# A change to a kernel

A Trainium2 kernel in raw Bass. Each change is traced through the code before it is run; then its result is given, and at the end why.

## The inputs

From the reference program:

~~~python
D_MODEL = 1024
BATCH = 1
SEQ = 1024
DEPTH = 1
GRID_W = 64
CTX_LEN = 256
A_HEAD_DIM = 64
A_HEADS = D_MODEL // A_HEAD_DIM
A_WIDTH = A_HEADS * A_HEAD_DIM
A_DECAY_LORA = 64
A_ICLR_LORA = 64
A_CONV = 3
R_QK_DIM = 256
R_HEADS = D_MODEL // R_QK_DIM
R_V_DIM = 2 * R_QK_DIM
R_QK_WIDTH = R_HEADS * R_QK_DIM
R_V_WIDTH = R_HEADS * R_V_DIM
R_CHUNK = 128
ROPE_BASE = 10000.0
NORM_EPS = 1e-6
A_GN_EPS = 64e-5
R_GN_EPS = 1e-5
L2_EPS = 1e-12
IN_SIZES = (3 * A_WIDTH, A_WIDTH, 2 * A_DECAY_LORA, 2 * A_ICLR_LORA,
            R_QK_WIDTH, R_QK_WIDTH, R_V_WIDTH, R_V_WIDTH, D_MODEL, D_MODEL)
N_IN = sum(IN_SIZES)
_first_inputs = first_inputs
_narrow_inputs = first_inputs
MIX_WIDTH = D_MODEL
ATTN_HEADS = 4
QK_HEAD_DIM = 64
V_HEAD_DIM = 2 * QK_HEAD_DIM
ATTN_WIDTH = ATTN_HEADS * V_HEAD_DIM
QK_WIDTH = ATTN_HEADS * 2 * QK_HEAD_DIM
ROT_DIM = QK_HEAD_DIM // 4
ROPE_THETA = 500000.0
QBLOCK = 128
RNN_WIDTH = MIX_WIDTH - ATTN_WIDTH
RNN_HEADS = 8
RNN_CONV_WIDTH = 4
def setup_inputs(seed=0):
    out = dict(first_inputs(seed))
    for name, value in second_inputs(seed + 1).items():
        if name != "x":
            out[name + "_2"] = value
    return out
def setup_inputs(seed=0):
    import zlib
    import numpy as np
    out = dict(_drawn_inputs(seed))
    spreads = {}
    factors = {}
    for name, (base, spread) in spreads.items():
        noise = np.random.default_rng([zlib.crc32(name.encode()), seed]).standard_normal(out[name].shape)
        drawn = base * np.exp(spread * noise) if base else spread * noise
        out[name] = jnp.asarray(drawn.astype(out[name].dtype))
    for name, factor in factors.items():
        out[name] = (out[name] * factor).astype(out[name].dtype)
    return out
~~~

## The kernel

This version passes the check below. Parts that the changes do not touch are left out, as marked.

~~~python
from contextlib import ExitStack
import numpy as np
import concourse.bass as bass
from concourse import mybir
F32 = mybir.dt.float32
F32R = mybir.dt.float32r
I32 = mybir.dt.int32
ALU = mybir.AluOpType
ACT = mybir.ActivationFunctionType
AX = mybir.AxisListType
P = 128
D = 1024
T = 1024
# ... lines 14 to 21 left out
PARAMS = [("norm_w", 8), ("ada_b", 24), ("c", 8), ("c_ctx", 8), ("conv_r", 24), ("conv_k", 24), ("conv_v", 24),
          ("w0", 16), ("a0", 16), ("k_k", 8), ("k_a", 8), ("r_k", 8), ("a_ln_w", 8), ("a_ln_b", 8),
          ("r_ln_w", 16), ("r_ln_b", 16), ("final_w", 8),
          ("norm1_w", 8), ("q_w", 1), ("k_w", 1), ("lam", 4), ("subln", 1), ("conv_rnn_w", 16), ("conv_rnn_b", 4),
          ("b_a", 4), ("b_x", 4), ("lru", 4), ("rnn_w", 4), ("norm2_w", 8), ("conv_f_w", 144), ("conv_f_b", 48),
          ("r_decay", 8)]
COL = {}
_n = 0
for _name, _w in PARAMS:
    COL[_name] = _n
# ... lines 32 to 34 left out
class Steps:
    def __init__(self, eng, sem, it=0, per=0, base=0):
        self.eng, self.sem, self.it, self.per, self.base, self.n = eng, sem, it, per, base, 0
    def done(self, ins):
        self.n += 1
        ins.then_inc(self.sem, 1)
        return ins
    def wait(self, back=0):
        self.eng.wait_ge(self.sem, self.it * self.per + (self.base + self.n - back))
def rep(ap, n):
    return ap.unsqueeze(1).to_broadcast([ap.shape[0], n, ap.shape[1]])
def loop(eng, rounds, body):
    if rounds == 1:
        body(0)
    else:
        with eng.Fori(0, rounds) as i:
            body(i)
class Ring:
    def __init__(self, nc, ctx):
        self.nc, self.uses = nc, 0
        sem = lambda n: ctx.enter_context(nc.semaphore(n))
# ... lines 56 to 69 left out
    def load(self, eng, src, i, per, l, split=False):
        if split:
            eng.wait_ge(self.cut, i * per + (self.split_base + l + 1))
        else:
            eng.wait_ge(self.free, i * per + (self.base - self.split_base + l + 1))
        b = (self.base + l) % NBUF
        eng.dma_start(self.buf[:, b], src).then_inc(self.full[b], 16)
    def landed(self, eng, i, per, l):
        n = self.base + l
        eng.wait_ge(self.full[n % NBUF], i * (16 * per // NBUF) + 16 * (n // NBUF + 1))
# ... lines 80 to 90 left out
    def split_first(self, eng, scalar):
# ... lines 92 to 94 left out
        if scalar:
            self.landed(eng, 0, 0, 0)
            self.nc.scalar.activation(hi, raw, ACT.Copy).then_inc(self.hi_done, 1)
        else:
            eng.wait_ge(self.hi_done, n + 1)
# ... lines 100 to 105 left out
        done = self.hi_part if k != self.order[-1] else self.hi_done
# ... lines 107 to 151 left out
def norm_inputs(nc, G, ring, xT, ada_w, w_first, u, uhl):
    MS, MT, CA, SP, SQ = 16, 24, 2 * HALF, TA // 2, TA // 4
    with ExitStack() as ctx:
        sb = lambda n, s: ctx.enter_context(nc.sbuf_tensor(n, s, F32))
        sem = lambda n: ctx.enter_context(nc.semaphore(n))
        par, ones, mod, eps, cst = G["par"], G["ones"], G["mod"], G["eps"], G["cst"]
# ... lines 158 to 172 left out
        conds = par[:, COL["c"]:COL["c"] + 16].rearrange("p (a b) -> p a b", a=2)
        with nc.Block() as block:
# ... lines 175 to 247 left out
            def _(dve):
# ... lines 249 to 260 left out
                b0, w0 = COL["ada_b"], COL["norm_w"]
# ... lines 262 to 300 left out
def project(nc, G, ring, u, uhl, w_in, w_rv, w_lora, proj, v_tok, X):
# ... lines 302 to 338 left out
    with ExitStack() as ctx:
        sb = lambda n, s: ctx.enter_context(nc.sbuf_tensor("pr_" + n, s, F32))
        sem = lambda n: ctx.enter_context(nc.semaphore("pr_" + n))
        par, epsv, cst = G["par"], G["eps"], G["cst"]
        K = lambda n: cst[:, CST[n] * P:(CST[n] + 1) * P]
        PC = lambda n, i: par[:, COL[n] + i:COL[n] + i + 1]
# ... lines 345 to 355 left out
        by = lambda t: t.rearrange("p (a b) -> p a b", b=P)
# ... lines 357 to 374 left out
        was = lambda e, eng, n, q: M[e].wait(eng, 0, f"{n}.{q}")
# ... lines 376 to 378 left out
        with nc.Block() as block:
            @block.sync
            def _(sp):
                def load(l):
                    ring.load(sp, w_in[l] if l < NF else w_rv[l - NF], 0, 0, l, split=True)
                def store(j):
                    l, m, c, w = jobs[j]
                    sp.wait_ge(taken[who[j]], nth[j])
                    if l < NF:
                        dst = proj[tile_of(j), :, c:c + w]
                    else:
                        dst = v_tok[(l - NF) // 2, m * P:(m + 1) * P, (l - NF) % 2 * CH:((l - NF) % 2 + 1) * CH]
                    sp.dma_start(dst, stage[:, j % NS, 0:w]).then_inc(stored[j % NS], 16)
# ... lines 392 to 429 left out
                for j in range(NJ + 1):
                    if j < NJ and first[jobs[j][0]] == j and jobs[j][0] + 2 < NF + NV:
                        load(jobs[j][0] + 2)
                    if j and kinds[j - 1] != "lora":
                        store(j - 1)
# ... lines 435 to 621 left out
            def _(dve):
# ... lines 623 to 643 left out
                def tap(n, e, k, name):
                    i, part = UNITS[n]
                    w = PARTS[part][1]
                    dst = {"k": k_, "v": v_, "r": r_}[e][:, 0:w]
                    ins = V.scalar_tensor_tensor(dst, raw[part][:, "kvr".index(e), k:k + w], PC(f"conv_{e}", i + 8 * k), dst, ALU.mult, ALU.add)
                    did("dve", ins, n, name)
# ... lines 650 to 681 left out
                def portion(n, p):
# ... lines 683 to 685 left out
                    if p == 1:
                        was("act", dve, n, "tk")
                        tap(n, "k", 1, "ck1")
                        was("dve", dve, n, "ck1")
                        tap(n, "k", 2, "ck")
                        was("act", dve, n, "tv")
                        tap(n, "v", 1, "cv1")
                        was("dve", dve, n, "cv1")
                        tap(n, "v", 2, "cv")
                    elif p == 2 and x_part:
                        was("act", dve, n, "tr")
                        tap(n, "r", 1, "cr1")
                        was("dve", dve, n, "cr1")
                        tap(n, "r", 2, "cr")
# ... lines 700 to 729 left out
                a, b = COL["r_k"], COL["r_ln_b"] + 16
# ... lines 731 to 734 left out
                for y, q in ((0, "w0"), (1, "a0")):
                    V.tensor_scalar(der[:, y], par[:, COL[q]:COL[q] + 16], 0.5, None, ALU.mult).then_inc(der_ready, 1)
                V.tensor_scalar(der[:, 2, 0:8], par[:, COL["k_a"]:COL["k_a"] + 8], 0.5, None, ALU.mult).then_inc(der_ready, 1)
                V.tensor_scalar(der[:, 2, 8:16], par[:, COL["k_a"]:COL["k_a"] + 8], -0.5, 1.0, ALU.mult, ALU.add).then_inc(der_ready, 1)
                V.tensor_scalar(der[:, 3, 0:8], par[:, COL["k_a"]:COL["k_a"] + 8], -1.0, 2.0, ALU.mult, ALU.add).then_inc(der_ready, 1)
# ... lines 740 to 747 left out
class Marks:
    def __init__(self, nc, ctx, name, names):
        self.sem = ctx.enter_context(nc.semaphore(name)) if ctx is not None else nc.alloc_semaphore(name)
# ... lines 751 to 758 left out
    def done(self, ins, name):
        assert self.names[self.n % len(self.names)] == name, (self.names[self.n % len(self.names)], name)
        self.n += 1
        ins.then_inc(self.sem, 1)
    def wait(self, eng, i, name):
        eng.wait_ge(self.sem, i * len(self.names) + self.at[name])
# ... lines 765 to 784 left out
def rwkv(nc, G, proj, Xd, oa, v_tok, rope):
    with nc.cleanup_on_exit(), ExitStack() as ctx:
        sb = lambda n, s, d=F32: ctx.enter_context(nc.sbuf_tensor("b_" + n, s, d))
        sem = lambda n: nc.alloc_semaphore("b_" + n)
        cst, par = G["cst"], G["par"]
        K = lambda n: cst[:, CST[n] * P:(CST[n] + 1) * P]
        PC = lambda n, i: par[:, COL[n] + i:COL[n] + i + 1]
# ... lines 792 to 796 left out
        Vv = [even["V"], sb("V", [P, TA])[:]]
# ... lines 798 to 855 left out
        before = lambda i, n: (i, n - 1) if n else (i - 1, 4)
        after = lambda i, n: ((i, n + 1) if n < 4 else (i + 1, 0)) if (i, n) != UNITS_B[-1] else None
# ... lines 858 to 862 left out
        with nc.Block() as block:
            @block.sync
            def _(sp):
# ... lines 866 to 888 left out
                def store(i):
                    pool_t.wait(sp, i, "o4")
                    sp.dma_start(oa[i], o[i % 2][:]).then_inc(stored, 16)
# ... lines 892 to 900 left out
                for i in range(HP):
# ... lines 902 to 905 left out
                    for n in range(1, 5):
# ... lines 907 to 911 left out
                        if n == 3 and i:
                            store(i - 1)
# ... lines 914 to 1302 left out
                    dve_t.done(V.tensor_tensor(t, t, osq[:], ALU.mult), "on")
# ... lines 1304 to 1437 left out
def retention(nc, G, ring, proj, v_tok, rope, oa, orr, w_next):
    NH = R_HEADS
    BWD = [9, 8, 7, 6, 5, 4, 3, 2, 1]
    with nc.cleanup_on_exit(), ExitStack() as ctx:
        sb = lambda n, s: ctx.enter_context(nc.sbuf_tensor("c_" + n, s, F32))
        sem = lambda n: nc.alloc_semaphore("c_" + n)
        cst, par, epsv = G["cst"], G["par"], G["eps"]
# ... lines 1445 to 1455 left out
        on = sb("on", [P, 2, HALF])
        og = sb("og", [P, 2, 4, P])
        gr = sb("gr", [P, 2, 4, HALF])
        sm = sb("sm", [P, 2, P])
# ... lines 1460 to 1472 left out
        s_done, sm_done, o_done, added, bn_done, ba_done, root, rec, nm_done, on_done, tr_done, og_done, out_done, stored = (
            sem(n) for n in ("s", "sm", "o", "add", "bn", "ba", "root", "rec", "nm", "on", "tr", "og", "out", "stored"))
# ... lines 1475 to 1481 left out
        with nc.Block() as block:
# ... lines 1483 to 1536 left out
            def _(act):
                A = nc.scalar.activation
                A(lg[:].rearrange("p a b -> p (a b)"), par[:, COL["r_decay"]:COL["r_decay"] + 8], ACT.Exp).then_inc(lg_exp, 1)
# ... lines 1540 to 1562 left out
                def feature(i, t):
# ... lines 1564 to 1566 left out
                    for f in range(4):
                        c = 4 * i + f
                        ins = A(og[:, t % 2, f], ps[:, 6, f * P:(f + 1) * P], ACT.Identity,
                                scale=par[:, COL["r_ln_w"] + c:COL["r_ln_w"] + c + 1], bias=par[:, COL["r_ln_b"] + c:COL["r_ln_b"] + c + 1])
# ... lines 1571 to 1600 left out
            def _(pe):
# ... lines 1602 to 1662 left out
                def o(i, t):
# ... lines 1664 to 1671 left out
                    mmul(dst, sm[:, t % 2], v[t], start=True, stop=False)
# ... lines 1673 to 1710 left out
            def _(dve):
# ... lines 1712 to 1772 left out
                def scored(i, t):
# ... lines 1774 to 1777 left out
                    V.tensor_tensor(sm[:, t % 2], ps[:, 2 + t % 2, 0:P], DT[:, i], ALU.mult).then_inc(sm_done, 1)
# ... lines 1779 to 1789 left out
                def invert(i, t):
                    dve.wait_ge(root, at(i, t))
                    V.reciprocal(rs[:, t % 2:t % 2 + 1], rs[:, t % 2:t % 2 + 1]).then_inc(rec, 1)
# ... lines 1793 to 1834 left out
class Cut:
# ... lines 1836 to 1843 left out
    def wait(self, eng, tiles):
        eng.wait_ge(self.lo_ready, self.base + tiles)
HK = 4
A_HEADS = 4
RT = 4
LRU_PAD = 3
# ... lines 1850 to 1863 left out
def mix(nc, G, ring, oa, orr, w_a, w_r, w_o, gates, xT, w2, w_v2, a1, qk, v, xg, x2, rope, table, mask, mask_dram):
# ... lines 1865 to 1867 left out
    with ExitStack() as ctx:
        sem = lambda n: ctx.enter_context(nc.semaphore(f"mx_{n}"))
        sb = lambda n, s, d=F32: ctx.enter_context(nc.sbuf_tensor(f"mx_{n}", s, d))
        par, mod, ones, epsv = G["par"], G["mod"], G["ones"], G["eps"]
# ... lines 1872 to 1878 left out
        xr = xg[:, 0:RT * (LRU_PAD + T)].rearrange("p (k t) -> p k t", k=RT)
        gr = xg[:, RT * (LRU_PAD + T):].rearrange("p (k t) -> p k t", k=RT)
# ... lines 1881 to 1902 left out
        place = lambda j: (qk[:, j // 2] if j < 16 else xr[:, j // 2 - 8, LRU_PAD:] if j < 24 else gr[:, j // 2 - 12])[:, (j % 2) * HALF:(j % 2 + 1) * HALF]
        weight = lambda p: w_a[2 * p:2 * p + 2] if p < 2 else w_r[2 * (p - 2):2 * (p - 2) + 2] if p < MP else w_o[2 * (p - MP):2 * (p - MP) + 2]
        gate_part = {1: 0, MP - 1: 1}
        with nc.Block() as block:
# ... lines 1907 to 1923 left out
            def _(pool):
# ... lines 1925 to 1933 left out
                for k in range(KT):
# ... lines 1935 to 1940 left out
                    if k == 3:
                        pool.wait_ge(stored, 16 * KT)
                        nc.gpsimd.memset(xr[:, :, 0:LRU_PAD], 0.0).then_inc(padded, 1)
                pool.wait_ge(padded, 1)
                pool.wait_ge(table_in, 32)
            def source(eng, p, k):
                n = HK * p + k
                if p >= MP:
                    if eng is not None:
                        eng.wait_ge(gated, KT + n - HK * MP + 1)
                    return merged[:, n - HK * MP]
                if eng is not None:
                    eng.wait_ge(raw_in[n % 2], 16 * (n // 2 + 1))
# ... lines 1954 to 2121 left out
            def _(dve):
# ... lines 2123 to 2128 left out
                def turn_head(k, last):
                    x = qk[:, k]
                    if not last:
                        dve.wait_ge(h_root, k + 1)
                        dve.wait_ge(cleared, 2)
                        w = qw[:] if k < 4 else par[:, COL["k_w"]:COL["k_w"] + 1]
# ... lines 2135 to 2145 left out
                f0, n0 = COL["final_w"], COL["norm1_w"]
# ... lines 2147 to 2160 left out
                            if p:
                                dve.wait_ge(taken, j - 15)
                            if p == MP and m == 0 and h == 0:
                                dve.wait_ge(init_in, 16 * KT)
                            if p in (0, 2):
                                ins = V.tensor_copy(dst[:, m, cols], ps[:, j % NB])
                            elif p < MP:
                                ins = V.tensor_tensor(dst[:, m, cols], ps[:, j % NB], dst[:, m, cols], ALU.add)
                            else:
                                ins = V.scalar_tensor_tensor(dst[:, m, cols], ps[:, j % NB], mod[:, 16 + m, 0:1], dst[:, m, cols], ALU.mult, ALU.add)
                            ins.then_inc(taken, 1)
                        if p in gate_part:
                            n = KT * gate_part[p] + m
                            dve.wait_ge(sg_in[n % 2], 16 * (n // 2 + 1))
                            dve.wait_ge(taken, j + 1)
                            ins = V.tensor_tensor(dst[:, m], dst[:, m], sg[:, n % 2], ALU.mult)
                            if gate_part[p]:
                                ins.then_inc(mul, 1)
                                dve.wait_ge(mul, m + 1)
                                ins = V.tensor_tensor(merged[:, m], merged[:, m], dst[:, m], ALU.add)
                            ins.then_inc(gated, 1)
                        if m % 4 == 0:
                            ring.split_lo(dve, 2 * p + m // 4 + 1)
                        if p < LAST:
                            if m % 2 == 0:
                                lo(p + 1, m // 2)
                        else:
                            weigh(m)
                            if m:
                                lo_y(m - 1)
                lo_y(KT - 1)
                ring.split_lo(dve, 2 * RP + 1)
                dve.wait_ge(root, 3)
                dve.wait_ge(spread, 2)
                for h in range(2):
                    cols = slice(h * HALF, (h + 1) * HALF)
                    ins = V.scalar_tensor_tensor(s_row[:, cols], ps[:, 6 + h], 1.0 / D, r_row[:, cols], ALU.mult, ALU.mult)
                ins.then_inc(stat, 1)
                dve.wait_ge(stat, 1)
                V.tensor_tensor(s_row, s_row, r_row, ALU.mult).then_inc(stat, 1)
                dve.wait_ge(root, 5)
                V.tensor_tensor(s_row, s_row, r_row, ALU.mult).then_inc(s_ready, 1)
                dve.wait_ge(s_ready, 1)
                for j in range(32):
                    if j == 16:
                        dve.wait_ge(stored, 16 * KT)
                    dve.wait_ge(made, N1 + j + 1)
                    V.tensor_tensor(place(j), ps[:, (N1 + j) % NB], s_row[:, (j % 2) * HALF:(j % 2 + 1) * HALF], ALU.mult).then_inc(taken, 1)
                    if j and j % 4 == 0:
                        ring.split_lo(dve, 2 * RP + j // 4 + 1)
                    if 6 <= j < 10:
                        for k in (2 * j - 12, 2 * j - 11):
                            V.scalar_tensor_tensor(other[:, k], other[:, k], par[:, f0 + k:f0 + k + 1], r_row, ALU.mult, ALU.mult).then_inc(x2_ready, 1)
                    if j == 5:
                        V.memset(swap, 0.0).then_inc(cleared, 1)
                        V.tensor_scalar(qw[:], par[:, COL["q_w"]:COL["q_w"] + 1], -(64 ** -0.5), None, ALU.mult).then_inc(cleared, 1)
                    if j == 8:
                        dve.wait_ge(spread, 3)
                        V.tensor_copy(tk[:], ps[:, 7, 0:8]).then_inc(stat, 1)
                    if 12 <= j < 28:
                        turn_head((j - 12) // 2, j % 2)
                ring.split_lo(dve, 2 * RP + 9)
                dve.wait_ge(h_done, KT)
                dve.wait_ge(taken, N1 + 32)
        cut.base += HK * RP + KT
        ring.end(2 * RP + 10, split=True)
def heads_kept(ring):
    return ring.buf[:, (ring.base + 1) % NBUF].rearrange("p k c -> p (k c)").rearrange("p (a t) -> p a t", a=2)
def attend(nc, G, ring, qk, v, mask, w_a, w_x, xr, gr, cat, w_next):
    LAM0 = 0.8 - 0.6
    with nc.cleanup_on_exit(), ExitStack() as ctx:
# ... lines 2232 to 2238 stand in the diff
        id_r, mask_r = sb("id_r", [P, P], F32R), sb("mask_r", [P, P], F32R)
        raw, sq = sb("raw", [P, 2, 8, P]), sb("sq", [P, 8, P])
        ms, fac, sub_w = sb("ms", [P, 8]), sb("fac", [P, 8]), sb("sub_w", [P, 1])
        out = heads_kept(ring)
# ... lines 2243 to 2249 stand in the diff
        K = lambda n: G["cst"][:, CST[n] * P:(CST[n] + 1) * P]
        units = [(h, t) for h in range(A_HEADS) for t in range(T // P)]
        NU = len(units)
        lam_s, lam_e, scores, nb_ready, exp_ready, diff, turned, aT_ready, made, taken, lstep, rounded = (
            sem(m) for m in ("lam_s", "lam_e", "scores", "nb", "exp", "diff", "turned", "aT", "made", "taken", "lstep", "rounded"))
        squared, meaned, log_ready, root, scaled, flipped, head_out = (
            sem(m) for m in ("sq", "mean", "log", "root", "scaled", "flipped", "out"))
        w_in, e_ready, l_ready, hb_ready, cstep, conv = (sem(m) for m in ("w", "e", "l", "hb", "cstep", "conv"))
        gate_a, gate_x, th_a, th_x, ex, ex2, tn, u_ready, m_ready, rt, scan, y_ready = (
            sem(m) for m in ("gate_a", "gate_x", "th_a", "th_x", "ex", "ex2", "tn", "u", "m", "rt", "scan", "y"))
        y_stored, head_stored = ([sem(f"{n}{b}") for b in range(2)] for n in ("y_stored", "stored"))
        S = ps[:, 0:4].rearrange("p (c b) f -> p c (b f)", c=2)
        TR = ps[:, 4:6].rearrange("p a f -> p (a f)")
        warm = ctx.enter_context(nc.sbuf_tensor("at_warm", [P, 1], F32))
        flat_at = lambda h, x: ps[:, 4 + x] if h + 1 == A_HEADS else ps[:, 1 + 2 * x]
        with nc.Block() as block:
            @block.sync
            def _(sp):
                sp.dma_start(wg[:, 0], w_a).then_inc(w_in, 16)
                sp.dma_start(wg[:, 1], w_x).then_inc(w_in, 16)
                ring.load(sp, w_next[0], 0, 0, 0, split=True)
                for k in range(RT):
                    sp.wait_ge(y_ready, k + 1)
                    sp.dma_start(cat[:, 4 + k], y[:, k % 2]).then_inc(y_stored[k % 2], 16)
                for b in range(2):
# ... lines 2275 to 2283 stand in the diff
            def _(pe):
                pe.wait_ge(lstep, 1)
                nc.tensor.matmul(ps[:, 7, 0:2], K("heads64"), lp[:], start=True, stop=True).then_inc(lam_s, 1)
                pe.wait_ge(rounded, 2)
                def sc(n):
                    h, t = units[n]
                    w = (t + 1) * P
                    if n >= 1:
                        pe.wait_ge(exp_ready, 2 * n)
                    if t == 4:
                        pe.wait_ge(th_x, h + 1)
                    for b in range(0, w, HALF):
                        for c in range(2):
                            r = slice(64 * c, 64 * c + 64)
                            nc.tensor.matmul(S[:, c, b:min(w, b + HALF)], qk[r, h, t * P:(t + 1) * P],
                                             qk[r, 4 + h, b:min(w, b + HALF)], start=True, stop=b + HALF < w)
                    for c in range(2):
                        nc.tensor.matmul(S[:, c, t * P:w], id_r[:], mask_r[:], start=False, stop=True).then_inc(scores, 1)
                def tr(n):
                    h, t = units[n]
                    pe.wait_ge(diff, n + 1)
                    if n >= 1:
                        pe.wait_ge(aT_ready, n)
                    for b in range(t + 1):
                        mm = nc.tensor.transpose(TR[:, b * P:(b + 1) * P], p[:, n % 2, 0, b * P:(b + 1) * P], K("ident"))
                    mm.then_inc(turned, 1)
                def av(n):
                    h, t = units[n]
                    pe.wait_ge(aT_ready, n + 1)
                    if n >= 2:
                        pe.wait_ge(taken, n - 1)
                    else:
                        pe.wait_ge(lam_e, 1)
                    for b in range(t + 1):
                        mm = nc.tensor.matmul(ps[:, 6 + n % 2, 0:P], aT[:, n % 2, b], v[:, b, h * P:(h + 1) * P], start=b == 0, stop=b == t)
                    mm.then_inc(made, 1)
                def gates(k, x):
                    if x == 0:
                        pe.wait_ge(conv, k + 1)
                        if k >= 2:
                            pe.wait_ge(head_out, k - 1)
                        if k == 0:
                            pe.wait_ge(w_in, 32)
                        else:
                            pe.wait_ge(exp_ready, 16 * k)
                    else:
                        pe.wait_ge(th_a, k + 1)
                    for half in range(2):
                        mm = nc.tensor.matmul(ps[:, 1 + 2 * half], wg[:, x, k], xc[k % 2][:, half * HALF:(half + 1) * HALF], start=True, stop=True)
                    mm.then_inc(gate_x if x else gate_a, 1)
                def flip(h):
                    pe.wait_ge(scaled, h + 1)
                    for t in range(8):
                        mm = nc.tensor.transpose(flat_at(h, t // 4)[:, t % 4 * P:(t % 4 + 1) * P], raw[:, h % 2, t], K("ident"))
                    mm.then_inc(flipped, 1)
                for n in range(NU):
                    h, t = units[n]
                    sc(n)
                    if t == 1:
                        gates(h, 0)
                    if t == 2:
                        gates(h, 1)
# ... lines 2346 to 2357 stand in the diff
                flip(A_HEADS - 1)
            @block.scalar
            def _(act):
                A = nc.scalar.activation
                act.wait_ge(lam_s, 1)
                A(lam[:, 0:2], ps[:, 7, 0:2], ACT.Exp).then_inc(lam_e, 1)
                act.wait_ge(hb_ready, 1)
                A(l0[:, 1], l0[:, 0], ACT.Exp, scale=-1.0).then_inc(e_ready, 1)
                act.wait_ge(e_ready, 1)
# ... lines 2367 to 2378 stand in the diff
                    if n >= 2:
                        act.wait_ge(made, n - 1)
                    A(aT[:, n % 2].rearrange("p a b -> p (a b)")[:, 0:w], TR[:, 0:w], ACT.Copy).then_inc(aT_ready, 1)
                def take(n):
                    h, t = units[n]
                    act.wait_ge(made, n + 1)
                    if t == 0 and h >= 2:
                        act.wait_ge(flipped, h - 1)
                    A(raw[:, h % 2, t], ps[:, 6 + n % 2, 0:P], ACT.Copy).then_inc(taken, 1)
                def square(h):
                    act.wait_ge(taken, 8 * h + 8)
                    if h:
                        act.wait_ge(meaned, h)
                    A(sq[:], raw[:, h % 2], ACT.Square).then_inc(squared, 1)
                def norm(h):
                    act.wait_ge(meaned, h + 1)
                    A(fac[:], ms[:], ACT.Ln, bias=G["eps"][:, 0:1]).then_inc(log_ready, 1)
                    act.wait_ge(log_ready, h + 1)
                    A(fac[:], fac[:], ACT.Exp, scale=-0.5).then_inc(root, 1)
                def end(h):
                    act.wait_ge(flipped, h + 1)
                    if h >= 2:
                        act.wait_ge(head_stored[h % 2], 16 * (h // 2))
                    A(out[:, h % 2, 0:HALF], flat_at(h, 0), ACT.Copy, scale=sub_w[:])
                    A(out[:, h % 2, HALF:T], flat_at(h, 1), ACT.Copy, scale=sub_w[:]).then_inc(head_out, 1)
                def open_a(k):
                    act.wait_ge(gate_a, k + 1)
                    if k:
                        act.wait_ge(tn, k)
                    A(ra[:, 0:HALF], ps[:, 1], ACT.Tanh, scale=0.5, bias=hb[:, 0, k:k + 1])
                    A(ra[:, HALF:T], ps[:, 3], ACT.Tanh, scale=0.5, bias=hb[:, 0, k:k + 1]).then_inc(th_a, 1)
                def open_x(k):
                    act.wait_ge(gate_x, k + 1)
                    if k:
                        act.wait_ge(scan, k)
                    A(ix[:, 0:HALF], ps[:, 1], ACT.Tanh, scale=0.5, bias=hb[:, 1, k:k + 1])
                    A(ix[:, HALF:T], ps[:, 3], ACT.Tanh, scale=0.5, bias=hb[:, 1, k:k + 1]).then_inc(th_x, 1)
                def decay(k):
                    act.wait_ge(th_a, k + 1)
                    if k:
                        act.wait_ge(scan, k)
                    A(aa[:], ra[:], ACT.Exp, scale=hb[:, 2, k:k + 1], bias=hb[:, 2, k:k + 1]).then_inc(ex, 1)
                def decay2(k):
                    if k:
                        act.wait_ge(m_ready, k)
                    A(a2[:], ra[:], ACT.Exp, scale=hb[:, 3, k:k + 1], bias=hb[:, 3, k:k + 1]).then_inc(ex2, 1)
                def bend(k):
                    if k:
                        act.wait_ge(u_ready, 2 * k)
                    A(tt[:], ra[:], ACT.Tanh, scale=l1[:, k:k + 1], bias=l1[:, k:k + 1]).then_inc(tn, 1)
                def rise(k):
                    act.wait_ge(m_ready, k + 1)
                    A(tt[:], tt[:], ACT.Sqrt, scale=0.25).then_inc(rt, 1)
                for n in range(NU):
                    h, t = units[n]
                    exp(n, 0)
                    exp(n, 1)
                    if n >= 1:
                        turn_out(n - 1)
                    if n >= 2:
                        take(n - 2)
                    if t == 0 and h >= 2:
                        end(h - 2)
                    if t == 1:
                        open_a(h)
                        if h:
                            square(h - 1)
                    if t == 2:
                        open_x(h)
                        decay(h)
                    if t == 3:
                        decay2(h)
                        bend(h)
                    if t == 4 and h:
                        norm(h - 1)
                    if t == 5:
                        rise(h)
                A(warm[:], G["eps"][:, 0:1], ACT.Ln)
                turn_out(NU - 1)
                take(NU - 2)
                take(NU - 1)
                square(A_HEADS - 1)
                end(A_HEADS - 2)
                norm(A_HEADS - 1)
                end(A_HEADS - 1)
            @block.vector
            def _(dve):
                V = nc.vector
                c0 = COL["lam"]
                s = Steps(dve, lstep)
                s.done(V.tensor_tensor(lp[:], par[:, c0:c0 + 4:2], par[:, c0 + 1:c0 + 4:2], ALU.mult))
                V.tensor_copy(id_r[:], K("ident")).then_inc(rounded, 1)
                V.tensor_copy(mask_r[:], mask).then_inc(rounded, 1)
                lru = par[:, COL["lru"]:COL["lru"] + RT]
                s.done(V.tensor_scalar(l1[:], lru, -1.0, None, ALU.mult))
                s.done(V.tensor_scalar(hb[:, 0], par[:, COL["b_a"]:COL["b_a"] + RT], 0.5, None, ALU.mult))
                s.done(V.tensor_scalar(hb[:, 1], par[:, COL["b_x"]:COL["b_x"] + RT], 0.5, None, ALU.mult))
                s.done(V.tensor_scalar(sub_w[:], par[:, COL["subln"]:COL["subln"] + 1], 1.0 - LAM0, None, ALU.mult))
                s.wait()
                V.tensor_tensor(l0[:, 0], l1[:], lru, ALU.max).then_inc(hb_ready, 1)
                s.done(V.tensor_scalar(l1[:], l1[:], 0.0, None, ALU.max))
                dve.wait_ge(lam_e, 1)
                s.done(V.tensor_tensor(lam[:, 2:3], lam[:, 1:2], lam[:, 0:1], ALU.subtract))
                s.wait()
                s.done(V.tensor_scalar(lam[:, 3:4], lam[:, 2:3], -LAM0, None, ALU.add))
                dve.wait_ge(l_ready, 1)
                s.done(V.tensor_tensor(l1[:], l1[:], l0[:, 1], ALU.add))
                s.wait()
                s.done(V.tensor_scalar(hb[:, 2], l1[:], -4.0, None, ALU.mult))
                s.done(V.tensor_scalar(hb[:, 3], l1[:], -8.0, None, ALU.mult))
                s.done(V.tensor_scalar(l1[:], l1[:], 4.0, None, ALU.mult))
                s.wait()
                dve.nop().then_inc(hb_ready, 1)
                def peak(n, c):
                    w = (units[n][1] + 1) * P
                    dve.wait_ge(scores, 2 * n + c + 1)
                    if n >= 2 and c == 0:
                        dve.wait_ge(exp_ready, 2 * n - 2)
                    V.tensor_reduce(nb[:, n % 2, c:c + 1], S[:, c, 0:w], AX.X, ALU.min).then_inc(nb_ready, 1)
                def soft(n):
                    h, t = units[n]
# ... lines 2500 to 2517 stand in the diff
                    V.scalar_tensor_tensor(ms[:], ms[:], 1.0 / P, r0[:, h % 2], ALU.mult, ALU.mult).then_inc(meaned, 1)
                def scale(h):
                    dve.wait_ge(root, h + 1)
# ... lines 2521 to 2533 stand in the diff
                        V.scalar_tensor_tensor(x[:], xr[:, k, j:j + T], wc, x[:], ALU.mult, ALU.add).then_inc(conv if j == 3 else cstep, 1)
                def admit(k):
                    dve.wait_ge(th_x, k + 1)
                    dve.wait_ge(conv, k + 1)
                    V.scalar_tensor_tensor(ix[:], ix[:], 1.0, xc[k % 2][:], ALU.add, ALU.mult).then_inc(u_ready, 1)
                def spare(k):
                    dve.wait_ge(tn, k + 1)
                    dve.wait_ge(ex2, k + 1)
                    V.scalar_tensor_tensor(tt[:], a2[:], 1.0, tt[:], ALU.add, ALU.mult).then_inc(m_ready, 1)
                def enter(k):
                    dve.wait_ge(rt, k + 1)
                    dve.wait_ge(u_ready, 2 * k + 1)
                    V.tensor_tensor(ix[:], ix[:], tt[:], ALU.mult).then_inc(u_ready, 1)
                def run(k):
                    dve.wait_ge(u_ready, 2 * k + 2)
                    dve.wait_ge(ex, k + 1)
                    V.tensor_tensor_scan(xc[k % 2][:], aa[:], ix[:], 0.0, ALU.mult, ALU.add).then_inc(scan, 1)
                def leave(k):
                    dve.wait_ge(scan, k + 1)
                    if k >= 2:
                        dve.wait_ge(y_stored[k % 2], 16 * (k // 2))
                    V.tensor_tensor(y[:, k % 2], xc[k % 2][:], gr[:, k], ALU.mult).then_inc(y_ready, 1)
                for n in range(NU):
                    h, t = units[n]
                    if n >= 1:
                        soft(n - 1)
                    peak(n, 0)
# ... lines 2561 to 2567 stand in the diff
                        admit(h)
                    if t == 4:
                        spare(h)
                    if t == 5 and h:
                        scale(h - 1)
                    if t == 6:
                        enter(h)
                    if t == 7:
# ... lines 2576 to 2583 stand in the diff
                scale(A_HEADS - 1)
                dve.wait_ge(y_ready, RT)
FT = 24
PADF = 2
def out_up(nc, G, ring, cat, w_o, x2, w_up, w_down, xb, ff, out):
    NB, RP, DP = 6, 2, FT // HK
    LAST = RP - 1
    N_UP = 2 * FT
    NS = HK * RP + KT
    with ExitStack() as ctx:
        sem = lambda n: ctx.enter_context(nc.semaphore(f"ou_{n}"))
        sb = lambda n, s, d=F32: ctx.enter_context(nc.sbuf_tensor(f"ou_{n}", s, d))
        par, epsv = G["par"], G["eps"]
        ident = G["cst"][:, CST["ident"] * P:(CST["ident"] + 1) * P]
        raw = G["area"](4096, 2, T)
        kept, ORDER = heads_kept(ring), [2, 3, 0, 1]
        a0, ext = sb("a0", [P, 2, HK, T], F32R), sb("ext", [P, 2, HK, T], F32R)
        s_row, side = G["area"](4096 + 2 * T, T), G["area"](4096 + 3 * T, T)
        sq, sums, r_sums, part = raw, raw[:, 0, 0:HALF], side[:, 0:HALF], side[:, HALF:T]
        raw_in = [sem("in0"), sem("in1")]
        init_in, made, taken = sem("init"), sem("made"), sem("taken")
        squared, summed, root, spread, s_ready = (sem(n) for n in ("sq", "summed", "root", "spread", "s_row"))
        r_sq, r_summed, r_root, r_spread, r_ready, step2 = (sem(n) for n in ("r_sq", "r_summed", "r_root", "r_spread", "r_row", "step2"))
        up_made, up_taken, padded, step, convolved, gelu, done = (
            sem(m) for m in ("up_made", "up_taken", "padded", "step", "convolved", "gelu", "done"))
        stored = [sem("stored0"), sem("stored1")]
        d_in, d_made, d_taken, d_stored = [sem("d_in0"), sem("d_in1")], sem("d_made"), sem("d_taken"), sem("d_stored")
        ps = ctx.enter_context(nc.psum_tensor("ou_ps", [P, 8, HALF], F32))
        cut = G["cut"]
        ring.place(ctx, split=True, buf=False)
        ring.in_parts(ORDER)
        with ExitStack() as early:
            a1 = early.enter_context(nc.sbuf_tensor("ou_a1", [P, 2, HK, T], F32R))
        a = [a0, a1]
        up_in, gc, vc = sb("up_in", [P, 2, PADF + T]), sb("gc", [P, 2, T]), sb("vc", [P, 2, T])
        hp = lambda x, k: a[0][:, x, k] if k < HK else ext[:, x, k - HK]
        n2, rw = COL["norm2_w"], COL["rnn_w"]
        two = lambda n: ps[:, 2 * ((n + 1) % 3):2 * ((n + 1) % 3) + 2].rearrange("p a b -> p (a b)")
        with nc.Block() as block:
            @block.sync
            def _(sp):
                for k in range(2):
                    sp.dma_start(raw[:, k % 2], cat[:, k]).then_inc(raw_in[k % 2], 16)
                sp.dma_start(xb[:], x2).then_inc(init_in, 16)
                cut.wait(sp, 2)
                ring.load(sp, w_o[1], 0, 0, 1, split=True)
                for k in range(HK, 2 * HK):
                    cut.wait(sp, k - 1)
                    if k >= HK + 2:
                        sp.wait_ge(r_sq, k - HK - 1)
                    sp.dma_start(raw[:, k % 2], cat[:, k]).then_inc(raw_in[k % 2], 16)
                for l in range(2, 4):
                    ring.load(sp, w_o[l], 0, 0, l, split=True)
                for l in range(FT):
                    ring.load(sp, w_up[l], 0, 0, 2 * RP + l, split=True)
                for n in range(FT):
                    if n == 0:
                        sp.wait_ge(summed, KT)
                    if n >= 2:
                        cut.wait(sp, NS + n - 1)
                    sp.wait_ge(stored[n % 2], 16 * (n // 2 + 1))
                    sp.dma_start(raw[:, n % 2], ff[n]).then_inc(d_in[n % 2], 16)
                    if n == 1 or n % 4 == 3 and n > 3:
                        for g in range(2):
                            ring.load(sp, w_down[n // 4 * 2 + g], 0, 0, 2 * RP + FT + n // 4 * 2 + g, split=True)
            @block.gpsimd
            def _(pool):
                pool.wait_ge(up_made, 1)
                nc.gpsimd.memset(up_in[:, :, 0:PADF], 0.0).then_inc(padded, 1)
                pool.wait_ge(padded, 1)
                for m in range(KT):
                    pool.wait_ge(d_taken, 16 * (DP - 1) + 2 * m + 2)
# ... lines 2656 to 2658 left out
            def source_d(eng, n):
                if eng is not None:
                    eng.wait_ge(d_in[n % 2], 16 * (n // 2 + 1))
                return raw[:, n % 2]
            def source(eng, n):
                if 2 <= n < HK:
                    return kept[:, n - 2]
                if eng is not None:
                    eng.wait_ge(raw_in[n % 2], 16 if n < 2 else 16 * (n // 2))
                return raw[:, n % 2]
            @block.scalar
            def _(act):
# ... lines 2671 to 2707 left out
                for l in range(FT):
                    if l:
                        ring.split_hi(act, 2 * RP + l + 1)
                    act.wait_ge(convolved, 2 * l + 1)
# ... lines 2712 to 2840 left out
            def _(dve):
# ... lines 2842 to 2881 left out
                def shape(l, m, n, dst, col, bias):
# ... lines 2883 to 2889 left out
                    V.scalar_tensor_tensor(dst, up_in[:, m, 2:2 + T], col(2), dst, ALU.mult, ALU.add).then_inc(convolved, 1)
                def multiply(l):
                    dve.wait_ge(gelu, l + 1)
                    dve.wait_ge(convolved, 2 * l + 2)
                    V.tensor_tensor(vc[:, l % 2], gc[:, l % 2], vc[:, l % 2], ALU.mult).then_inc(done, 1)
                for l in range(FT):
                    for m in range(2):
                        n = 2 * l + m
                        dst = gc[:, l % 2] if m == 0 else vc[:, l % 2]
                        col = lambda j: par[:, l + COL["conv_f_w"] + 2 * FT * j + FT * m:][:, 0:1]
                        bias = par[:, l + COL["conv_f_b"] + FT * m:][:, 0:1]
                        dve.wait_ge(up_made, n + 1)
                        if n >= 2:
                            dve.wait_ge(convolved, n - 1)
# ... lines 2904 to 2934 left out
def build(nc, din, out):
    with ExitStack() as ctx:
        sb = lambda n, s: ctx.enter_context(nc.sbuf_tensor(n, s, F32))
        G = {"par": sb("par", [P, N_PAR]), "ones": sb("ones", [P, P]), "mod": sb("mod", [P, 24, 2]),
             "eps": sb("eps", [P, 8]), "cst": sb("cst", [P, len(CST) * P]), "par_dram": din["par"], "cst_dram": din["cst"]}
# ... lines 2940 to 2955 left out
        G["u_ready"], G["cst_in"] = ctx.enter_context(nc.semaphore("u_ready")), ctx.enter_context(nc.semaphore("cst_in"))
# ... lines 2957 to 2971 left out
        with ExitStack() as c1:
# ... lines 2973 to 2976 left out
            xg = sb("xg", [P, RT * (LRU_PAD + T) + RT * T])
# ... lines 2978 to 2981 left out
            xr = xg[:, 0:RT * (LRU_PAD + T)].rearrange("p (k t) -> p k t", k=RT)
            gr = xg[:, RT * (LRU_PAD + T):].rearrange("p (k t) -> p k t", k=RT)
            attend(nc, G, ring, qk, v, mask, din["w_gate_a"], din["w_gate_x"], xr, gr, cat_dram, din["w_out_2"])
# ... lines 2985 to 2987 left out
def layouts(z):
# ... lines 2989 to 2999 left out
    conv = np.asarray(z["a_conv"])[0]
    tok = np.concatenate([np.asarray(z["x"])[0], np.asarray(z["ctx"])[0]], axis=0)
    vec = {"norm_w": z["norm_w"], "ada_b": z["ada_b"], "c": z["c"], "c_ctx": z["c_ctx"],
           "conv_r": conv[:, :D], "conv_k": conv[:, D:2 * D], "conv_v": conv[:, 2 * D:],
# ... lines 3004 to 3007 left out
           "lam": np.concatenate([np.tile(np.asarray(z[n])[0], 2) for n in ("lambda_q1_2", "lambda_k1_2", "lambda_q2_2", "lambda_k2_2")]),
           "subln": z["subln_w_2"], "conv_rnn_w": z["conv_rnn_w_2"], "conv_rnn_b": z["conv_rnn_b_2"],
# ... lines 3010 to 3012 left out
    par = np.concatenate([rows(vec[n]) for n, _ in PARAMS], axis=1)
    w2 = np.asarray(z["w_in_2"])[0]
    up = np.asarray(z["w_up_2"])[0].reshape(D, 2, FT, P).transpose(0, 2, 1, 3).reshape(D, 2 * FT * P)
    def diagonal(g):
        out = np.zeros((RT, P, P), np.float32)
# ... lines 3018 to 3049 left out
~~~

## The check

Each version is built for the chip and then run in the instruction-level simulator with its race detector on. The run must end, and the outputs must be finite and agree with the reference within bounds. A version can fail by a data race, a semaphore race, a deadlock, NaN or inf, wrong values, a read of memory that it has not written, or a refusal by the build. The simulator fills memory that was never written with NaN and refuses most reads of bytes that still belong to an earlier tile.

## Change 1, to the kernel above

~~~diff
--- before.py
+++ after.py
@@ -2232,7 +2232,7 @@
         sem = lambda m: nc.alloc_semaphore(f"at_{m}")
         sb = lambda n, s, d=F32: ctx.enter_context(nc.sbuf_tensor("at_" + n, s, d))
         p, aT = sb("p", [P, 2, 2, T]), sb("aT", [P, 2, T // P, P])
-        nb, sm, rc = sb("nb", [P, 2, 2]), sb("sm", [P, 2, 2]), sb("rc", [P, 2, 2])
+        nb, sm, rc = sb("nb", [P, 2, 2]), sb("sm", [P, 2, 8, 2]), sb("rc", [P, 2])
         ratio = sb("ratio", [P, 2])
         r0 = sb("r0", [P, 2, 8])
         lp, lam = sb("lp", [P, 2]), sb("lam", [P, 4])
@@ -2243,7 +2243,7 @@
         wg = sb("wg", [P, 2, RT, P])
         xc = [sb(f"xc{b}", [P, T]) for b in range(2)]
         ra, ix, aa, a2, tt = (sb(n, [P, T]) for n in ("ra", "ix", "aa", "a2", "tt"))
-        y = sb("y", [P, 2, T])
+        y, term, tstep = sb("y", [P, 2, T]), sb("term", [P, T]), sem("tstep")
         hb, l0, l1 = sb("hb", [P, 4, RT]), sb("l0", [P, 2, RT]), sb("l1", [P, RT])
         ps = ctx.enter_context(nc.psum_tensor("at_ps", [P, 8, HALF], F32))
         par = G["par"]
@@ -2275,9 +2275,29 @@
                     sp.wait_ge(y_stored[b], 8 * RT)
             @block.gpsimd
             def _(pool):
-                for h in range(2):
+                def tap(k, j):
+                    wc = par[:, COL["conv_rnn_w"] + 4 * j + k:COL["conv_rnn_w"] + 4 * j + k + 1]
+                    b = COL["conv_rnn_b"] + k
+                    x = xc[k % 2]
+                    if j == 0:
+                        if k >= 2:
+                            pool.wait_ge(y_ready, k - 1)
+                        nc.gpsimd.tensor_scalar(x[:], xr[:, k, 0:T], wc, par[:, b:b + 1], ALU.mult, ALU.add).then_inc(cstep, 1)
+                    else:
+                        pool.wait_ge(cstep, 3 * k + j)
+                        nc.gpsimd.tensor_scalar(term[:], xr[:, k, j:j + T], wc, None, ALU.mult).then_inc(tstep, 1)
+                        pool.wait_ge(tstep, 3 * (k - 1) + j)
+                        nc.gpsimd.tensor_tensor(x[:], x[:], term[:], ALU.add).then_inc(conv if j == 3 else cstep, 1)
+                def store(h):
                     pool.wait_ge(head_out, h + 1)
                     pool.dma_start(cat[:, h], out[:, h]).then_inc(head_stored[h], 16)
+                for k in (1, 2):
+                    for j in range(4):
+                        tap(k, j)
+                store(0)
+                for j in range(4):
+                    tap(3, j)
+                store(1)
                 for h in range(2):
                     pool.wait_ge(head_stored[h], 16)
             @block.tensor
@@ -2346,12 +2366,12 @@
                     if t == 0 and h >= 2:
                         pe.wait_ge(exp_ready, 2 * n)
                         flip(h - 2)
+                    if n >= 2:
+                        av(n - 2)
                     if n >= 1:
                         tr(n - 1)
-                    if n >= 2:
-                        av(n - 2)
+                av(NU - 2)
                 tr(NU - 1)
-                av(NU - 2)
                 pe.wait_ge(exp_ready, 2 * NU)
                 flip(A_HEADS - 2)
                 av(NU - 1)
@@ -2367,12 +2387,15 @@
                 A(l0[:, 1], l0[:, 1], ACT.Ln, bias=1.0).then_inc(l_ready, 1)
                 act.wait_ge(hb_ready, 2)
                 def exp(n, c):
-                    w = (units[n][1] + 1) * P
+                    h, t = units[n]
+                    w = (t + 1) * P
                     act.wait_ge(nb_ready, 2 * n + c + 1)
+                    if h >= 2 and t == 0 and c == 0:
+                        act.wait_ge(meaned, h - 1)
                     if n >= 2 and c == 0:
                         act.wait_ge(turned, n - 1)
                     A(p[:, n % 2, c, 0:w], S[:, c, 0:w], ACT.Exp, scale=-1.0, bias=nb[:, n % 2, c:c + 1],
-                      accum_out=sm[:, n % 2, c:c + 1]).then_inc(exp_ready, 1)
+                      accum_out=sm[:, h % 2, t, c:c + 1]).then_inc(exp_ready, 1)
                 def turn_out(n):
                     w = (units[n][1] + 1) * P
                     act.wait_ge(turned, n + 1)
@@ -2500,18 +2523,16 @@
                     w = (t + 1) * P
                     b = n % 2
                     dve.wait_ge(exp_ready, 2 * n + 2)
-                    s.done(V.reciprocal(rc[:, b], sm[:, b]))
+                    s.done(V.reciprocal(rc[:, b:b + 1], sm[:, h % 2, t, 1:2]))
                     s.wait()
-                    if t == 0 and h >= 2:
-                        dve.wait_ge(meaned, h - 1)
-                    s.done(V.tensor_copy(r0[:, h % 2, t:t + 1], rc[:, b, 0:1]))
-                    s.done(V.scalar_tensor_tensor(ratio[:, b:b + 1], sm[:, b, 0:1], lam[:, 3:4], rc[:, b, 1:2], ALU.mult, ALU.mult))
+                    s.done(V.scalar_tensor_tensor(ratio[:, b:b + 1], sm[:, h % 2, t, 0:1], lam[:, 3:4], rc[:, b:b + 1], ALU.mult, ALU.mult))
                     s.wait()
                     V.scalar_tensor_tensor(p[:, b, 0, 0:w], p[:, b, 1, 0:w], ratio[:, b:b + 1], p[:, b, 0, 0:w],
                                            ALU.mult, ALU.add).then_inc(diff, 1)
                 def mean(h):
                     dve.wait_ge(squared, h + 1)
                     s.done(V.tensor_reduce(ms[:], sq[:], AX.X, ALU.add))
+                    s.done(V.reciprocal(r0[:, h % 2], sm[:, h % 2, :, 0]))
                     s.wait()
                     s.done(V.tensor_tensor(ms[:], ms[:], r0[:, h % 2], ALU.mult))
                     s.wait()
@@ -2521,13 +2542,12 @@
                     s.done(V.tensor_tensor(fac[:], fac[:], r0[:, h % 2], ALU.mult))
                     s.wait()
                     V.tensor_tensor(raw[:, h % 2], raw[:, h % 2], fac[:].unsqueeze(2).to_broadcast([P, 8, P]), ALU.mult).then_inc(scaled, 1)
-                def tap(k, j):
+                def tap(j):
+                    k = 0
                     wc = par[:, COL["conv_rnn_w"] + 4 * j + k:COL["conv_rnn_w"] + 4 * j + k + 1]
                     b = COL["conv_rnn_b"] + k
                     x = xc[k % 2]
                     if j == 0:
-                        if k >= 2:
-                            dve.wait_ge(y_ready, k - 1)
                         V.tensor_scalar(x[:], xr[:, k, 0:T], wc, par[:, b:b + 1], ALU.mult, ALU.add).then_inc(cstep, 1)
                     else:
                         dve.wait_ge(cstep, 3 * k + j)
@@ -2561,7 +2581,7 @@
                     peak(n, 1)
                     if n == 0:
                         for j in range(4):
-                            tap(0, j)
+                            tap(j)
                     if t == 2 and h:
                         mean(h - 1)
                     if t == 3:
@@ -2576,8 +2596,6 @@
                         run(h)
                     if t == 0 and h:
                         leave(h - 1)
-                    if t >= 4 and h + 1 < RT:
-                        tap(h + 1, t - 4)
                 soft(NU - 1)
                 leave(RT - 1)
                 mean(A_HEADS - 1)
~~~

### Trace

1. The hunks in order.
- Allocation: `sm` becomes [P, 2, 8, 2], `rc` becomes [P, 2].
- `term` [P, T] and semaphore `tstep` are added.
- Pool gains `tap(k, j)` for k = 1, 2, 3 and `store(h)`. It touches `xc`, `xr`, `term`, `cstep`, `conv`, `tstep`, `y_ready`.
- PE: `av(n - 2)` moves ahead of `tr(n - 1)`, and likewise in the tail. PSUM banks 4 to 7 are involved.
- ScalarE `exp`: the accumulator goes to `sm[:, h % 2, t, c]`, with a new wait on `meaned`.
- DVE `soft`: one reciprocal of column 1, no copy to `r0`. `mean` fills `r0` from `sm`.
- DVE `tap(j)` is fixed to k = 0, and the loop for taps of head h + 1 is removed.

2. Shapes and operands. `rc[:, b:b+1]` and `sm[:, h % 2, t, 1:2]` are both [P, 1]. `sm[:, h % 2, :, 0]` is [P, 8] with step 2, matching `r0[:, h % 2]`. Pool's operands `xc`, `xr`, `term`, `par` all lie in SBUF, so the PSUM ban on that engine is not touched. `term` is written by `tensor_scalar` before each add reads it, and the add waits on `tstep` for it.

3. Does `sm` get overwritten too early? Head 2 reuses slot 0. `exp(16, 0)` waits `meaned >= 1`, and `meaned` 1 follows the `s.wait()` after `r0`'s reciprocal in `mean(0)`. Later units of head 2 are behind it on ScalarE. `mean(0)` runs at n = 10, after `soft(9)`, whose wait `exp_ready >= 20` covers head 0's sixteen accumulators. For head 3, `exp(24, 0)` waits `meaned >= 2`. `r0[:, 0]` is next written at `mean(2)`, behind `scale(0)` and its `s.wait()`. The statistics rewrite holds.

4. Does the PE swap make a cycle? At n = 2 the queue is `sc(2)`, `av(0)`, `tr(1)`. `av(0)` waits `aT_ready >= 1`, raised by `turn_out(0)` in ScalarE's trip 1, which waits `turned >= 1` from `tr(0)` in PE's trip 1. ScalarE's `turn_out(1)` waits `turned >= 2` from `tr(1)`, after `av(0)`. At n = 10, `av(8)` waits `aT_ready >= 9` (ScalarE trip 9) and `taken >= 7` (trip 8). `exp(10, 0)` waits `turned >= 9`, from `tr(8)` in PE trip 9. In the tail `av(30)` waits `aT_ready >= 31`, from ScalarE trip 31, and `taken >= 29`, from trip 30. Every wait points backwards, so no cycle arises.

5. Can Pool block the rest? `tap(2, 0)` waits `y_ready >= 1`, from `leave(0)` at n = 8; `gates(2, 0)` wants `conv >= 3` at n = 17. `store(0)` waits `head_out >= 1`, from `end(0)` at n = 16. `tap(3, 0)` waits `y_ready >= 2`, from `leave(1)` at n = 16; `gates(3, 0)` comes at n = 25. Progress exists. `tap(2, 0)` overwrites `xc[0]` only after `leave(0)` has read it, and PE's reads are behind `th_x`, `admit(0)`.

6. `tstep` counts: k = 1 waits 1, 2, 3; k = 2 waits 4, 5, 6; k = 3 waits 7, 8, 9. Each is Pool's own increment, with no other writer. Within one k, the next `term` write waits on `cstep` from the preceding add.

7. Who increments `cstep` now? DVE at k = 0 gives three increments (j = 0, 1, 2), and Pool gives three per k for 1, 2, 3. The waits expect the old serial order: DVE's `dve.wait_ge(cstep, 3 * k + j)` wants 1, 2, 3, Pool's k = 1 wants 4, 5, 6. Is Pool's first increment held behind DVE's third? The code of `tap(1, 0)` is:
`if k >= 2: pool.wait_ge(y_ready, k - 1)`, then `nc.gpsimd.tensor_scalar(...).then_inc(cstep, 1)`.
With k = 1 the condition is false. Pool opens its program with `tap(1, 0)`, so nothing printed in this block precedes that increment.

8. Run it. DVE reaches its taps at n = 0 only after the parameter steps, `lam_e`, `l_ready` and both `peak` calls of unit 0. Pool needs one pass over 1024 elements from the block's start. Pool can therefore put `cstep` at 1 before DVE's j = 0. DVE then issues j = 0 and meets `wait_ge(cstep, 1)` at once, on Pool's increment, though j = 0 has not completed. With j = 0 done the value is 2, so the wait for 2 before j = 2 passes without j = 1. In the other order DVE's own increments meet the waits. Different increments can thus meet the same wait, and no edge orders them.

9. What memory does that expose? j = 1 reads `x[:]` = `xc[0]`, just written by j = 0. The Trainium skill's VectorE page says DRAIN does not make a same-engine read-after-write safe without a semaphore. So a data hazard on `xc[0]` follows from the semaphore fault, as its consequence.

10. `conv` has the same flaw. Pool's `tap(1, 1)` needs `cstep >= 4`, all three DVE increments plus its own, so it follows DVE's j = 2. DVE's j = 3, the first `conv` increment, is not waited for by Pool. `tap(1, 3)` waits `cstep >= 6` and Pool's own `tstep >= 3`, so its `conv` increment is unordered with DVE's, and PE's `wait_ge(conv, 1)` could in principle be met by either.

11. `term` across k: `tap(2, 1)` writes it after `cstep >= 7`, which comes from `tap(2, 0)` and not from the add in `tap(1, 3)` that reads it. `tap(2, 0)` is itself a Pool compute instruction behind that add, so its increment covers the add, and the wait orders this write.

12. Forecast. The unordered Pool increment of `cstep` against DVE's waits for 1, 2 and 3 stands on every schedule and is met at unit 0. The `xc[0]` hazard comes through it and could be what is named instead. Shapes, statistics and the PE order look sound. A semaphore race is expected first.

Verdict before the run: it fails with a semaphore race (chance of passing: 4 in 100).

### Result

The version failed with a semaphore race.

~~~text
SemaphoreRace: DVE (I-39019) waits for semaphore $220 at_cstep >= 1, which can be met by Pool (I-37824) (incremented it to 1) and also by DVE (I-39017) (incremented it to 2): on hardware the wait may pass after either.
~~~

## Trying a fix

Steps 7 and 8 found it: DVE's at_cstep >= 1 (I-39019) is met by Pool's unguarded tap(1, 0) (I-37824) or DVE's j = 0 (I-39017). A Pool wait for conv >= k supplies the missing order, closing step 10 too.

~~~diff
--- before.py
+++ after.py
@@ -2281,4 +2281,5 @@
                     x = xc[k % 2]
                     if j == 0:
+                        pool.wait_ge(conv, k)
                         if k >= 2:
                             pool.wait_ge(y_ready, k - 1)
~~~

Pool's first increments of `cstep` and `conv` now follow DVE's j = 3, which itself follows the wait for 3. For k = 2 and 3 the wait covers the last add, so `term` is free. DVE reaches its four taps at n = 0 without needing Pool, so no cycle appears. Counts and space stay unchanged. The remaining risk is a fault in the statistics or PE reordering that the first error hid; their printed waits look complete. Chance of passing: 88 in 100.

The patched version passed the check.

The pass confirms that the new wait leaves no fault that the check sees; the patched version was not run on a chip. It cures the fault and keeps the taps on Pool. It gives up Pool's `tap(1, 0)` beside DVE's taps at k = 0, and Pool's later k = 1 taps beside DVE's j = 3. Giving Pool its own step and completion semaphores would keep both. No run tested the `sm` or PE hunk alone.

## Why change 1 failed

Where every increment is 1, as on `cstep` and `conv`, the rule is that an increment which a wait did not count must be ordered after that wait, or after the increments that the wait counted. The message applies it: a wait that two unordered increments can meet may pass after either. Before the change DVE alone incremented `cstep` and `conv`, each tap behind the one before it, and that protected these lines.

A chip could be harmed when Pool increments first: j = 1 could start before j = 0 has landed in `xc[0]`. This was not run on one.

The trace in hindsight. The forecast was right. Steps 7 and 8 decided it, and the values 1 and 2 in the message are those of step 8.

Step 4 is false in "At n = 2 the queue is `sc(2)`, `av(0)`, `tr(1)`": `gates(0, 1)` stands between `sc(2)` and `av(0)`. It waits `th_a >= 1`, raised by `open_a(0)` in ScalarE's trip 1, so no cycle follows.

The `conv` fault of step 10 holds by the code, but the message does not test it. In the patched version Pool's `conv` increments follow DVE's, because `tap(1, 0)` waits for `conv >= 1`. The pass supports steps 3 to 5 in the simulator only. As to step 11, `tap(2, 0)` now also waits for the add of `tap(1, 3)`.

To carry over. When part of a counted sequence moves to a second engine, list every incrementer of each semaphore it keeps, and for each wait on it, on any engine, check that every increment which the wait does not count is ordered after the wait or after the increments that it counts.
